# A change to a kernel

A Trainium2 kernel in raw Bass. Each change is traced through the code before it is run; then its result is given, and at the end why.

## The inputs

From the reference program:

~~~python
D_MODEL = 1024
BATCH = 1
SEQ = 256
DEPTH = 1
D_MIX = D_MODEL
HEAD_DIM = 64
RET_WIDTH = D_MIX // 2
SB_WIDTH = D_MIX - RET_WIDTH
N_RET_HEADS = RET_WIDTH // HEAD_DIM
N_SB_HEADS = SB_WIDTH // HEAD_DIM
RET_CHUNK = 128
SB_BLOCK = 128
ROPE_BASE = 10000.0
IN_COLS = 4 * RET_WIDTH + 3 * SB_WIDTH
N_KEYS = 128
N_EXPERTS = N_KEYS * N_KEYS
PEER_HEADS = 8
PEER_TOPK = 16
PEER_QDIM = 256
PEER_HALF = PEER_QDIM // 2
PEER_BLOCK = 128
EPS = 1e-6
N_ATTN_HEADS = 8
N_KV_GROUPS = 2
HEADS_PER_GROUP = N_ATTN_HEADS // N_KV_GROUPS
ATTN_WIDTH = N_ATTN_HEADS * HEAD_DIM
CONV_WIDTH = D_MODEL - ATTN_WIDTH
KV_WIDTH = N_KV_GROUPS * HEAD_DIM
N_BRANCH = 3
CMP_BLOCK = 32
CMP_STRIDE = 16
CMP_HIDDEN = 4 * HEAD_DIM
SEL_BLOCK = 64
SEL_TOPK = 16
WINDOW = 512
Q_BLOCK = 128
CONV_K = 3
D_FF = 4 * D_MODEL
IN_WIDTH = ATTN_WIDTH + 6 * KV_WIDTH + N_BRANCH * N_ATTN_HEADS + 3 * CONV_WIDTH
NEG = -1e30
FORCE_BONUS = 1e4
_drawn_inputs = setup_inputs
def setup_inputs(seed=0):
    out = dict(first_inputs(seed))
    for name, value in second_inputs(seed + 1).items():
        if name != "x":
            out[name + "_2"] = value
    return out
def setup_inputs(seed=0):
    import zlib
    import numpy as np
    out = dict(_drawn_inputs(seed))
    spreads = {}
    factors = {'g_mix_norm_2': 3.368,
     'g_q_2': 8.0,
     'g_k_2': 8.0,
     'b_cmp1_2': 8.0,
     'b_cmp2_2': 38.911,
     'g_out_2': 4.856,
     'g_ffn_norm_2': 4.425}
    for name, (base, spread) in spreads.items():
        noise = np.random.default_rng([zlib.crc32(name.encode()), seed]).standard_normal(out[name].shape)
        drawn = base * np.exp(spread * noise) if base else spread * noise
        out[name] = __import__('jax').numpy.asarray(drawn.astype(out[name].dtype))
    for name, factor in factors.items():
        out[name] = (out[name] * factor).astype(out[name].dtype)
    return out
~~~

## The kernel

This version passes the check below. Parts that the changes do not touch are left out, as marked.

~~~python
from contextlib import ExitStack
import numpy as np
import concourse.bass as bass
from concourse import mybir
ALU = mybir.AluOpType
ACT = mybir.ActivationFunctionType
AX = mybir.AxisListType
F32 = mybir.dt.float32
F32R = mybir.dt.float32r
U32 = mybir.dt.uint32
I32 = mybir.dt.int32
P = 128
NB = 2
T = NB * P
D = 1024
KC = D // P
# ... lines 17 to 19 left out
CHUNK = 512
SLOT = KC * CHUNK
PARTS = 4
PART = SLOT // PARTS
RING = 2
EPS = 1e-6
PH = 8
PK = 16
NKEY = 128
# ... lines 29 to 36 stand in the diff
CSTEP = 16
NPAIR = CMPW // 2
CF = 256
NG = 2
R = NH // NG
# ... lines 42 to 53 left out
def constants():
# ... lines 55 to 74 left out
    parts["iota"] = np.tile(np.arange(NKEY), (P, 1))
    at, out = 0, []
# ... lines 77 to 87 left out
    for h in range(NH):
        table[:, 0, h] = np.where(rel >= 0, np.exp(log_g[h] * np.maximum(rel, 0)), 0)
        table[:, 1, h] = np.exp(log_g[h] * (P + rel))
    return (table * HD ** -0.5).astype(np.float32).reshape(P, -1)
# ... lines 92 to 101 stand in the diff
)
NTH = {(k, j): n for n, (k, j, _) in enumerate(STREAM)}
def emptied():
    found, count, place = {}, {"act": 0, "dve": 0}, 0
# ... lines 106 to 111 left out
RAW = ("ada", "cmp")
SPLIT_BEFORE = [sum(k not in RAW for k, _, _ in STREAM[:n]) * PARTS for n in range(len(STREAM) + 1)]
# ... lines 114 to 116 left out
EMPTIED = emptied()
# ... lines 118 to 128 left out
def two_blocks(nc, a, out, stop=None):
    ctx = ExitStack()
    with ctx:
        def sb(name, shape, dt=F32):
            return ctx.enter_context(nc.sbuf_tensor(name, shape, dt))
        def sem(name):
            return ctx.enter_context(nc.semaphore(name))
# ... lines 136 to 147 left out
        w_lo = sb("w_lo", [P, PARTS, PART], F32R)
        csilu = sb("csilu", [P, 2, KC])
        adab = sb("adab", [12, CHUNK])
        posi = sb("posi", [P, NB], I32)
        posf = sb("posf", [P, NB])
        st = sb("st", [P, 10, 16])
        cbias = sb("cbias", [P, 2, 2])
        w2 = sb("w2", [P, 2, 2, HD])
        b2 = sb("b2", [1, 2, HD])
# ... lines 157 to 163 stand in the diff
        kcn = sb("kcn", [64, 2, HD])
        kcq = sb("kcq", [64, HD])
        kcst = sb("kcst", [64, 4])
        kcmpT = sb("kcmpT", [P, 64])
        peT = sb("peT", [P, 2, NPAIR])
        with ExitStack() as peer_only:
            a_hi = peer_only.enter_context(nc.sbuf_tensor("a_hi", [P, 4, T], F32R))
            a_lo = peer_only.enter_context(nc.sbuf_tensor("a_lo", [P, 4, T], F32R))
            peer_arena = peer_only.enter_context(nc.sbuf_tensor("peer_arena", [P, 14336], F32))
        arena = sb("arena", [P, 16384])
        ps = ctx.enter_context(nc.psum_tensor("ps", [P, 8, 512], F32))
        psf = ps[:, :, :].rearrange("p b n -> p (b n)")
        def con(name, *dims):
            lo, hi = CONST[name]
            v = const[:, lo:hi]
            return v
        ident, ones = con("ident"), con("ones")
        SHIFT, SCALE, GATE1, GATE2 = (mod[:, k, :] for k in range(4))
# ... lines 182 to 191 left out
        def heads(v):
            return v.rearrange("p b (h d) -> p b h d", d=HD)
        def every_other(v, par):
            return v.rearrange("p (h u d) -> p u h d", u=2, d=HD)[:, par, :, :]
# ... lines 196 to 206 stand in the diff
        best1 = h_flat[:, 1536:1568].rearrange("p (b n) -> p b n", b=NB)
        top = h_flat[:, 1568:1632].rearrange("p (b k n) -> p b k n", b=NB, k=2)
        best = h_flat[:, 1632:1888].rearrange("p (b h n) -> p b h n", b=NB, h=PH)
        gsum = h_flat[:, 1888:1904].rearrange("p (b h) -> p b h", b=NB)
# ... lines 211 to 213 left out
        selT = late[:, 768:1536].rearrange("p (k t) -> p k t", k=3)
        gates_dram = nc.dram_tensor("gates_by_expert", (T // 16, P, NKEY * 16), F32, kind="Internal").ap()
# ... lines 216 to 224 left out
        pT = arena[:, o + 3072:o + 4608].rearrange("p (k r t) -> p k r t", k=3, r=R)
# ... lines 226 to 233 left out
        gmix, gout, gffn = SHIFT, SCALE, GATE1
# ... lines 235 to 243 left out
        ld_const, ld_x, ld_c, ld_gain, ld_early, ld_keys, ld_gates, ld_late, ld_cmp = (
            sem(s) for s in ("ld_const", "ld_x", "ld_c", "ld_gain", "ld_early", "ld_keys", "ld_gates", "ld_late", "ld_cmp"))
        w_in_slot = [sem(f"w_in_slot{k}") for k in range(RING)]
# ... lines 247 to 251 left out
        emptied_by = {"act": sem("emptied_by_act"), "dve": sem("emptied_by_dve")}
        dve_own, act_own, pool_own = sem("dve_own"), sem("act_own"), sem("pool_own")
# ... lines 254 to 260 left out
        S = {n: sem(n) for n in names}
        gates_stored = [sem(f"gates_stored{k}") for k in range(2)]
        gates_landed = [sem(f"gates_landed{k}") for k in range(2)]
# ... lines 264 to 268 left out
        def stands(eng, kind, j):
            n = NTH[kind, j]
            if kind in RAW:
                eng.wait_ge(w_used, RAW_BEFORE[n + 1])
            else:
                eng.wait_ge(parts_used, SPLIT_BEFORE[n + 1])
        def slot_left(eng, n):
            if STREAM[n][0] in RAW:
                eng.wait_ge(w_used, RAW_BEFORE[n + 1])
            elif n in BY_POOL:
                eng.wait_ge(split_lo_pool, SPLIT_BEFORE[n + 1] - POOL0)
            else:
                eng.wait_ge(split_lo, rests(SPLIT_BEFORE[n + 1]))
# ... lines 282 to 285 left out
        def part_of(kind, raw, u, cols=CHUNK):
            if kind in ("wq", "up"):
# ... lines 288 to 290 left out
        def split_part(kind, v, u, cols=CHUNK):
            if kind in ("wq", "up"):
                return v[:, u, :].rearrange("p (k n) -> p k n", n=P)
            return v[:, u, :].rearrange("p (k n) -> p k n", n=CHUNK)[:, :, 0:cols]
        def bank_set(i):
# ... lines 296 to 321 stand in the diff
        def _(sp):
            sp.dma_start(csilu[:, 0, :], a["c"]).then_inc(ld_c, 16)
            sp.dma_start(adab[:, :], a["ada_b"]).then_inc(ld_c, 16)
            sp.dma_start(const[:, :], a["const"]).then_inc(ld_const, 16)
            sp.dma_start(x_tok[:, :, :], a["x"].rearrange("(b p) n -> p b n", p=P)).then_inc(ld_x, 16)
            sp.dma_start(posi[:, :], a["positions"].rearrange("(b p) -> p b", p=P),
                         allow_slow_non_contiguous=True).then_inc(ld_x, 16)
            def weights(n):
# ... lines 330 to 348 left out
                sp.dma_start(dst, src).then_inc(w_in_slot[n % RING], 16)
            for n in range(RING):
                weights(n)
            sp.dma_start(gain1[:, 0, :], a["gain1"].partition_broadcast(P)).then_inc(ld_gain, 16)
            sp.dma_start(gain1[:, 1, :], a["gain2"].partition_broadcast(P)).then_inc(ld_gain, 16)
            sp.dma_start(arena[:, 13312:15360], a["decay"]).then_inc(ld_early, 16)
            sp.dma_start(rgain, a["ret_gain"].partition_broadcast(P)).then_inc(ld_early, 16)
            for k, name in enumerate(("sb_q", "sb_k", "sb_out", "g_q")):
                sp.dma_start(small[:, k, :], a[name].partition_broadcast(P)).then_inc(ld_early, 16)
            sp.dma_start(small[:, 4:7, :].rearrange("p k d -> p (k d)"),
                         a["g_k"].partition_broadcast(P)).then_inc(ld_early, 16)
            sp.dma_start(peT[:, :, :], a["pe"]).then_inc(ld_cmp, 16)
            sp.dma_start(cbias[:, :, :], a["b_cmp1"]).then_inc(ld_cmp, 16)
            sp.dma_start(w2[:, :, :, :], a["w_cmp2"].rearrange("v (f p) d -> p v f d", p=P)).then_inc(ld_cmp, 16)
            sp.dma_start(b2[:, :, :], a["b_cmp2"]).then_inc(ld_cmp, 16)
            for n in range(RING, NTH["wq", RING]):
# ... lines 365 to 371 stand in the diff
                if has_down(i):
                    par, _ = ring_turn(i, 0)
# ... lines 374 to 380 stand in the diff
                    sp.dma_start(wring[:, par, :], a["peer_down"][bass.ds(i * P + LEAD * P, P), :])\
# ... lines 382 to 398 stand in the diff
                weights(n)
            for b in range(NB):
                sp.wait_ge(S["x_out"], b + 1)
                sp.dma_start(out[b * P:(b + 1) * P, :], x_tok[:, b, :]).then_inc(S["stored"], 16)
            sp.wait_ge(S["stored"], 16 * NB)
        @block.tensor
        def _(pe):
            def slot(n, inner):
                pe.wait_ge(w_in_slot[n % RING], 16 * (n // RING + 1))
                return wring[:, n % RING, :].rearrange("p (k n) -> p k n", n=inner)
            def free_banks(n):
                place = EMPTIED[n][0]
                if place >= 2:
                    who, count = BY_PLACE[place - 2]
                    pe.wait_ge(emptied_by[who], count)
                return 2 * (place % 2)
            def ada(j):
# ... lines 416 to 422 left out
            def split_landed(n, u):
                if n in BY_POOL:
                    pe.wait_ge(split_lo_pool, SPLIT_BEFORE[n] - POOL0 + u + 1)
                else:
                    pe.wait_ge(split_lo, rests(SPLIT_BEFORE[n] + u + 1))
            def token_part(kind, u, bank, cols):
                hi, lo = (split_part(kind, v, u, cols) for v in (w_hi, w_lo))
                for kk in range(2):
                    k = 2 * u + kk
                    for b in range(NB):
# ... lines 433 to 436 left out
                        mm = pe.matmul(o, hT_lo[:, k, t], hi[:, kk, :], start=False, stop=(k == KC - 1))
                mm.then_inc(parts_used, 1)
            def column_part(bank, u):
                hi, lo = (v[:, u, :].rearrange("p (k n) -> p k n", n=P) for v in (w_hi, w_lo))
                o = psf[:, bank * 512 + u * T:bank * 512 + (u + 1) * T]
                for k in range(KC):
                    pe.matmul(o, hi[:, k, :], hT_hi[:, k, :], start=(k == 0), stop=False)
                    pe.matmul(o, hi[:, k, :], hT_lo[:, k, :], start=False, stop=False)
                    mm = pe.matmul(o, lo[:, k, :], hT_hi[:, k, :], start=False, stop=(k == KC - 1))
                mm.then_inc(parts_used, 1)
            def row_part(u, first, last):
                hi, lo = (v[:, u, :].rearrange("p (s n) -> p s n", n=512) for v in (w_hi, w_lo))
                for b in range(NB):
                    t = slice(b * P, (b + 1) * P)
                    for half in range(2):
# ... lines 452 to 454 left out
                        mm = pe.matmul(o, a_lo[:, u, t], hi[:, half, :], start=False, stop=last, skip_group_check=True)
                mm.then_inc(parts_used, 1)
            def by_tokens(kind, j):
                n = NTH[kind, j]
                bank = free_banks(n)
                for u in range(PARTS):
                    split_landed(n, u)
                    token_part(kind, u, bank, width(kind, j))
            def by_columns(kind, j):
                n = NTH[kind, j]
                bank = free_banks(n)
                for u in range(PARTS):
                    split_landed(n, u)
                    column_part(bank, u)
            def turn_round(src, what):
                for k in range(what):
                    for b in range(NB):
                        at = 4 * 512 + k * T + b * P
                        mm = pe.transpose(psf[:, at:at + P], src(k, b), ident)
# ... lines 474 to 477 left out
            def head_scores(bank, b4):
                for n, (jb, ib) in enumerate(PAIRS):
                    for c in range(4):
                        lo = HD * b4
                        mm = pe.matmul(ps[:, bank + n, c * P:(c + 1) * P], kT[lo:lo + HD, c, jb * P:(jb + 1) * P],
                                       qT[lo:lo + HD, c, ib * P:(ib + 1) * P], start=True, stop=True)
                return mm
            def head_values(bank, tile, v, b4):
                for hh in range(4):
# ... lines 487 to 489 left out
                    at = 4 * HD + hh * HD
                    pe.matmul(ps[:, bank, at:at + HD], w[1], v[:, 0, col:col + HD], start=True, stop=False)
                    mm = pe.matmul(ps[:, bank, at:at + HD], w[2], v[:, 1, col:col + HD], start=False, stop=True)
# ... lines 493 to 512 left out
            pe.wait_ge(emptied_by["act"], emptied_count("win", 2))
# ... lines 514 to 524 left out
            pe.wait_ge(emptied_by["act"], emptied_count("ada", 9))
# ... lines 526 to 547 left out
            def key_scores(j):
                pe.wait_ge(emptied_by["act"], emptied_count("wq", j))
                if j >= 2:
                    pe.wait_ge(S["sub_out"], j - 1)
                for b in range(NB):
                    for i in range(4):
                        mm = pe.matmul(ps[:, 4 + 2 * (j % 2) + b, i * NKEY:(i + 1) * NKEY],
                                       qryT[:, 4 * j + i, b * P:(b + 1) * P], keys[:, 4 * j + i, :], start=True, stop=True)
                mm.then_inc(S["sub_done"], 1)
            by_columns("wq", 0)
            pe.wait_ge(ld_keys, 16)
            for j in range(1, 4):
                by_columns("wq", j)
# ... lines 561 to 567 stand in the diff
            pe.wait_ge(S["sel_ready"], NB)
            for b in range(NB):
# ... lines 570 to 583 stand in the diff
            for bank in range(4, 8):
                pe.matmul(ps[:, bank, 0:P], ones[0:1, :], con("after")[0:1, :], start=True, stop=False,
                          skip_group_check=True)
# ... lines 587 to 593 stand in the diff
                for u in range(PARTS):
                    pe.wait_ge(S["a_lo_ready"], i * PARTS + (u + 1))
                    pe.wait_ge(split_lo, rests(up + (u + 1)))
                    row_part(u, False, False)
            expert_steps(pe.Fori, expert_products)
# ... lines 599 to 601 left out
            for j in range(3):
                by_tokens("win2", j)
            pe.wait_ge(S["kv_ready"], 1)
            for v in range(2):
                for g in range(NG):
                    for b in range(NB):
                        at = 4 * 512 + (v * NG + g) * T + b * P
# ... lines 609 to 618 stand in the diff
                    for m in range(NPAIR):
                        mm = pe.matmul(psf[:, at:at + 2 * NCMP], w[:, m, f * P:(f + 1) * P], blkT[:, v, m, :],
                                       start=(m == 0), stop=(m == NPAIR - 1))
                mm.then_inc(w_used, 1)
            by_tokens("win2", 5)
# ... lines 624 to 628 left out
            pe.wait_ge(emptied_by["act"], emptied_count("win2", 5))
# ... lines 630 to 633 left out
            for g in range(NG):
# ... lines 635 to 638 left out
                mm = pe.matmul(ps[:, 0, g * HD:(g + 1) * HD], ones[0:1, :], b2[:, 1, :], start=False, stop=True)
            mm.then_inc(S["kcmp"], 1)
            copied(7)
            def scores(i):
                br, lo = i // 2, HD * (i % 2)
                for r in range(R):
                    for b in range(NB):
                        at = bank_set(i) * 512 + (r * P if b == 0 else 512 + r * T)
                        mm = pe.matmul(psf[:, at:at + (b + 1) * P], qT2[lo:lo + HD, r, b * P:(b + 1) * P],
                                       kT2[lo:lo + HD, br, r // 2, 0:(b + 1) * P], start=True, stop=True)
                mm.then_inc(S["s_done"], 1)
            def weigh(i):
                br, pt, bank = i // 2, ptile[:, i % 2, :], bank_set(i)
                pe.wait_ge(S["p_ready"], i + 1)
                for n, (jb, ib) in enumerate(PAIRS):
                    for r in range(R):
                        lo = r * P if ib == 0 else 512 + r * T + jb * P
                        at = (bank + n) * 512 + r * P
                        mm = pe.transpose(psf[:, at:at + P], pt[:, lo:lo + P], ident)
                mm.then_inc(S["pt_done"], 1)
                pe.wait_ge(S["pt_out"], i + 1)
                if i >= 2:
                    pe.wait_ge(S["o_out"], i - 1)
                for r in range(R):
# ... lines 663 to 666 left out
                    at = (R + r) * HD
                    pe.matmul(o[:, at:at + HD], pT[:, 1, r, :], v[0], start=True, stop=False)
                    mm = pe.matmul(o[:, at:at + HD], pT[:, 2, r, :], v[1], start=False, stop=True)
                mm.then_inc(S["o_done"], 1)
# ... lines 671 to 675 left out
            for b in range(NB):
                for h in range(NH):
                    lo, g = HD * (h % 2), h // R
                    at = (3 + 4 * (h % 2)) * 512 + (b * R + h // 2) * CSTEP
                    mm = pe.matmul(psf[:, at:at + CSTEP], qT2[lo:lo + HD, h // 2, b * P:(b + 1) * P],
# ... lines 681 to 691 left out
            for b in range(NB):
                for g in range(NG):
                    at = 4 * 512 + (b * NG + g) * P
                    mm = pe.transpose(psf[:, at:at + P],
# ... lines 696 to 723 left out
        def _(act):
# ... lines 725 to 735 left out
            def split(kind, j, acts=None, last=None):
                n = NTH[kind, j]
                act.wait_ge(w_in_slot[n % RING], 16 * (n // RING + 1))
                for u in range(PARTS):
                    if acts is not None:
                        if last is not None:
                            act.wait_ge(parts_used, SPLIT_BEFORE[last] + u + 1)
                        act.copy(a_hi[:, u, :], acts[:, u, :]).then_inc(S["a_hi_ready"], 1)
                    if SPLIT_BEFORE[n]:
                        act.wait_ge(parts_used, SPLIT_BEFORE[n] + u + 1 - PARTS)
                    act.copy(split_part(kind, w_hi, u, width(kind, j)),
                             part_of(kind, wring[:, n % RING, :], u, width(kind, j))).then_inc(split_hi, 1)
# ... lines 748 to 776 left out
            for j in range(7):
                if j < 6:
                    split("win", j + 1)
                b0 = pair("win", j)
                empty("win", j, proj[:, :, j * HW:(j + 1) * HW], ps[:, b0:b0 + 2, :])
                if j == 3:
                    act.wait_ge(emptied_by["act"], emptied_count("win", 3))
# ... lines 784 to 815 left out
            def take_scores(j):
                bank = 4 + 2 * (j % 2)
                act.wait_ge(S["sub_done"], j + 1)
                act.copy(score[:, :, 2 * j:2 * j + 2, :].rearrange("p b h n -> p b (h n)"), ps[:, bank:bank + 2, :])\
                    .then_inc(S["sub_out"], 1)
            for j in range(4):
                split(*(("wq", j + 1) if j < 3 else ("dn", 0)))
                b0 = pair("wq", j)
                empty("wq", j, qryT[:, 4 * j:4 * j + 4, :].rearrange("p c t -> p (c t)"),
                      psf[:, b0 * 512:b0 * 512 + 1024])
                if j >= 1:
# ... lines 827 to 847 stand in the diff
            act.sem_inc(gates_landed[0], 16)
            with act.Fori(0, T // (4 * TT)) as turn:
                for q in range(4):
# ... lines 851 to 857 stand in the diff
                    if e == 1:
                        act.wait_ge(S["spread_out"], group + 3)
                        act.dma_start(gates_dram[bass.ds(turn * 2 + u, 1), :, :].rearrange("g p n -> p (g n)"),
                                      spread[u].rearrange("p n t -> p (n t)")).then_inc(gates_stored[u], 16)
            def expert_split(i, k, up, parts, last_up=None):
                par, landed = ring_turn(i, up)
                act.wait_ge(w_in_slot[par], landed)
# ... lines 865 to 871 stand in the diff
                down, up = slot_parts(i)
                if has_down(i):
                    expert_split(i, k, 0, down)
                act.wait_ge(S["weighed"], i + 1)
# ... lines 876 to 882 stand in the diff
                                  gates_dram[:, :, bass.ds(i * (EF * 16) + 2 * EF * 16, 2 * EF * 16)]
                                  .rearrange("g p n -> p g n")).then_inc(gates_landed[(k // 2 + 1) % 2], 16)
            expert_steps(act.Fori, expert_acts)
# ... lines 886 to 888 left out
            split("win2", 0)
            h_round(6)
            def take_win2(j):
                b0, n = pair("win2", j), width("win2", j)
# ... lines 893 to 899 left out
            act.copy(kvA[64:P, :, :, 0:T - 1], kv[64:P, :, :, 1:T]).then_inc(S["kv_copied"], 1)
# ... lines 901 to 903 left out
            act.wait_ge(emptied_by["act"], emptied_count("win2", 2))
# ... lines 905 to 909 left out
            act.wait_ge(S["blk_ready"], 1)
            stands(act, "cmp", 1)
            for v in range(2):
                for f in range(2):
                    at = 6 * 512 + (2 * v + f) * 32
# ... lines 915 to 931 left out
            act.copy(kcmpT[:, :], ps[:, 3, 128:192]).then_inc(S["kct_copied"], 1)
            def exp_batch(i):
                act.wait_ge(S["s_max"], i + 1)
                for b in range(NB):
                    for r in range(R):
                        lo, n = (r * P, P) if b == 0 else (512 + r * T, T)
                        t = ptile[:, i % 2, lo:lo + n]
# ... lines 939 to 949 stand in the diff
            act.wait_ge(S["o_out"], 5)
            for b in range(NB):
                act.activation(tmp[:, b, :], h_tok[:, b, 0:HW], ACT.Square, accum_out=st[:, 0, b:b + 1])
# ... lines 953 to 963 left out
            for j in range(DFF // CHUNK + 1):
# ... lines 965 to 969 left out
                if j < DFF // CHUNK:
                    b0 = pair("up", j)
                    if j >= 2:
                        act.wait_ge(S["a_lo_ready"], (STEPS + j - 1) * PARTS)
                    empty("up", j, uT[:, j % 2, :, :].rearrange("p f t -> p (f t)"),
                          psf[:, b0 * 512:b0 * 512 + 1024], ACT.Relu)
        @block.gpsimd
        def _(pool):
            own = Chain(pool, pool_own)
            for n in BY_POOL:
                for u in range(PARTS):
                    pool.wait_ge(split_hi, SPLIT_BEFORE[n] + u + 1)
# ... lines 982 to 994 stand in the diff
                           gates_dram[:, :, 0:2 * EF * 16].rearrange("g p n -> p g n")).then_inc(ld_gates, 16)
            pool.wait_ge(S["tr_done"], 6)
            own(pool.memset(sh1[0:1, 0, :], 0.0))
            own(pool.memset(sh2[0:2, 0, :], 0.0))
            pool.wait_ge(emptied_by["act"], emptied_count("win2", 4))
# ... lines 1000 to 1005 left out
            pool.wait_ge(ld_late, 64)
            pool.wait_ge(S["u_shifted"], 64)
            pool.wait_ge(emptied_by["act"], emptied_count("win2", 5))
# ... lines 1009 to 1017 left out
        def _(dve):
# ... lines 1019 to 1022 left out
            def copy_round(r, dst):
                dve.wait_ge(S["tr_done"], r)
                dve.tensor_copy(dst, psf[:, 6 * 512:8 * 512]).then_inc(S["tr_copied_dve"], 1)
            def split(kind, j, acts=None, step=None):
                n = NTH[kind, j]
                for u in range(PARTS):
                    if acts is not None:
                        act_rest(acts, u, step)
                    dve.wait_ge(split_hi, SPLIT_BEFORE[n] + u + 1)
                    hi, lo = (split_part(kind, v, u, width(kind, j)) for v in (w_hi, w_lo))
                    dve.tensor_tensor(lo, part_of(kind, wring[:, n % RING, :], u, width(kind, j)), hi, ALU.subtract)\
                        .then_inc(split_lo, 1)
# ... lines 1035 to 1052 left out
            def norm_x(turn, sums, gain, shift=None):
                dve.wait_ge(S["sumsq"], sums)
                mean_eps(NB, D)
                dve.wait_ge(S["std"], turn)
# ... lines 1057 to 1198 left out
            for j in range(2):
                b0, cols = pair("wout", j), slice(j * CHUNK, (j + 1) * CHUNK)
# ... lines 1201 to 1233 left out
            with dve.Fori(0, PH // 2) as turn:
                dve.wait_ge(S["sub_out"], turn + 1)
# ... lines 1236 to 1273 left out
            both.finish()
            for b in range(NB):
                dve.tensor_tensor(gate[b], gate[b], gsum[:, b, :].unsqueeze(2).to_broadcast([P, PH, PK]), ALU.mult)\
                    .then_inc(S["sel_ready"], 1)
# ... lines 1278 to 1303 stand in the diff
                dve.tensor_tensor(a_lo[:, u, :], source[:, u, :], a_hi[:, u, :], ALU.subtract)\
                    .then_inc(S["a_lo_ready"], 1)
            def expert_rests(i, up, parts, source=None, step=None):
                par, _ = ring_turn(i, up)
                for u in range(PARTS):
                    if source is not None:
                        act_rest(source, u, step)
                    dve.wait_ge(split_hi, parts + (u + 1))
                    dve.tensor_tensor(w_lo[:, u, :], wring[:, par, u * PART:(u + 1) * PART], w_hi[:, u, :],
                                      ALU.subtract).then_inc(split_lo, 1)
            def expert_acts(i, k):
                down, up = slot_parts(i)
# ... lines 1316 to 1322 stand in the diff
                own(dve.tensor_tensor(h_tok[:, b, :], psf[:, 1024 * (2 + b):1024 * (3 + b)], GATE2, ALU.mult))
                dve.tensor_tensor(x_tok[:, b, :], x_tok[:, b, :], h_tok[:, b, :], ALU.add).then_inc(S["x2_ready"], 1)
            own(dve.memset(hdnT, 0.0))
# ... lines 1326 to 1328 left out
            dve.wait_ge(ld_late, 64)
            norm_x(3, 6, gmix)
# ... lines 1331 to 1336 left out
            dve.wait_ge(emptied_by["act"], emptied_count("win2", 0))
# ... lines 1338 to 1342 left out
            dve.wait_ge(emptied_by["act"], emptied_count("win2", 1))
# ... lines 1344 to 1358 left out
            ins.then_inc(S["blk_ready"], 1)
            split("win2", 4)
            dve.wait_ge(emptied_by["act"], emptied_count("win2", 2))
# ... lines 1362 to 1378 left out
            def bias_batch(i):
                pt, base = ptile[:, i % 2, :], bank_set(i) * 512
                dve.wait_ge(S["s_done"], i + 1)
                if i >= 2:
                    dve.wait_ge(S["pt_done"], i - 1)
                lo, hi = CONST["dist"]
                dist = const[:, lo:hi].rearrange("p (b s) -> p b s", b=NB)
                for b in range(NB):
                    for r in range(R):
                        at, n = (r * P, P) if b == 0 else (512 + r * T, T)
                        slope = 2.0 ** -(2 * r + i % 2 + 1)
                        ins = dve.scalar_tensor_tensor(pt[:, at:at + n], dist[:, b, 0:n], slope,
                                                       psf[:, base + at:base + at + n], ALU.mult, ALU.add)
                own(ins)
                dve.tensor_reduce(mx[:, i % 2, 0, :], pt[:, 0:512].rearrange("p (r s) -> p r s", r=R), AX.X, ALU.max,
# ... lines 1394 to 1405 stand in the diff
                    return dve.tensor_tensor(dst, src, c, ALU.mult)
                t = tmp[:, :, 0:coef.shape[2] * HD].rearrange("p b (h d) -> p b h d", d=HD)
                own(dve.tensor_tensor(t, src, c, ALU.mult))
                return dve.tensor_tensor(dst, dst, t, ALU.add)
            oh = heads(h_tok[:, :, 0:HW])
            def take_out(i):
                br, par = i // 2, i % 2
                s = sm[:, i % 2, :, :]
                own(dve.tensor_scalar(s, s, 1e-30, None, ALU.max))
                own(dve.reciprocal(s, s))
                own(dve.tensor_tensor(s, s, gatec[:, :, par::2, br + 1], ALU.mult))
                dve.wait_ge(S["o_done"], i + 1)
                own(add_branch(s, ps[:, bank_set(i) + 3, :].rearrange("p (b r d) -> p b r d", b=NB, r=R),
                               oh[:, :, par::2, :], br == 0))
                dve.sem_inc(S["o_out"], 1)
# ... lines 1421 to 1445 left out
            def compressed_weights():
                lo, hi = CONST["cmask"]
                mask = const[:, lo:hi].rearrange("p (b n) -> p b n", b=NB)
                dve.wait_ge(S["c_exp"], 1)
                dst = pcmp[:, :, :, 0:CSTEP]
                dve.tensor_tensor(dst, by_head(pcs), mask.unsqueeze(2).to_broadcast([P, NB, NH, CSTEP]), ALU.mult)\
                    .then_inc(S["c_ready"], 1)
                dve.wait_ge(S["c_ready"], 1)
                total, coef = (cst[:, k, :].rearrange("p (b h) -> p b h", b=NB) for k in (1, 2))
                own(dve.tensor_reduce(total, dst, AX.X, ALU.add))
                own(dve.tensor_scalar(total, total, 1e-30, None, ALU.max))
                own(dve.reciprocal(total, total))
                own(dve.tensor_tensor(coef, total, gatec[:, :, :, 0], ALU.mult))
                return coef
            compressed_norm()
# ... lines 1461 to 1477 stand in the diff
            dve.sem_inc(S["o_out"], 1)
            dve.wait_ge(S["sumsq"], 8)
            mean_eps(4, HW)
            dve.wait_ge(S["std"], 4)
            own(dve.reciprocal(st[:, 3, 0:4], st[:, 2, 0:4]))
            for b in range(NB):
                dve.scalar_tensor_tensor(h_tok[:, b, 0:HW], h_tok[:, b, 0:HW], st[:, 3, b:b + 1], gout[:, 0:HW],
                                         ALU.mult, ALU.mult)
                dve.scalar_tensor_tensor(h_tok[:, b, HW:D], z[:, b, Z_H:Z_H + HW], st[:, 3, 2 + b:3 + b],
                                         gout[:, HW:D], ALU.mult, ALU.mult).then_inc(S["h_ready"], 1)
# ... lines 1488 to 1490 left out
            for j in range(2):
                b0, cols = pair("wo", j), slice(j * CHUNK, (j + 1) * CHUNK)
                stands(dve, "wo", j)
                own(dve.tensor_tensor(x_tok[:, :, cols], x_tok[:, :, cols], ps[:, b0:b0 + 2, :], ALU.add))
                dve.sem_inc(emptied_by["dve"], 1)
                dve.sem_inc(S["x1_ready"], 1)
# ... lines 1497 to 1499 left out
            for j in range(DFF // CHUNK + 1):
# ... lines 1501 to 1504 left out
                if j < DFF // CHUNK:
                    t = uT[:, j % 2, :, :].rearrange("p f t -> p (f t)")
                    dve.wait_ge(emptied_by["act"], emptied_count("up", j))
# ... lines 1508 to 1563 left out
~~~

## The check

Each version is built for the chip and then run in the instruction-level simulator with its race detector on. The run must end, and the outputs must be finite and agree with the reference within bounds. A version can fail by a data race, a semaphore race, a deadlock, NaN or inf, wrong values, a read of memory that it has not written, or a refusal by the build. The simulator fills memory that was never written with NaN and refuses most reads of bytes that still belong to an earlier tile.

## Change 1, to the kernel above

~~~diff
--- before.py
+++ after.py
@@ -29,8 +29,9 @@
 NE = NKEY * NKEY
 EF = CHUNK // NKEY
 STEPS = NE // CHUNK
-LEAD = 3
-AR = LEAD + 1
+LEAD = 8
+OT = 4
+OB = 4
 TT = 8
 NCMP = 15
 CMPW = 32
@@ -92,10 +93,10 @@
 STREAM = (
     [("ada", j, "act") for j in range(4)] + [("win", j, "act") for j in range(7)]
     + [("ada", j, "act") for j in range(4, 10)] + [("wout", j, "dve") for j in range(2)]
-    + [("wq", j, "act") for j in range(4)] + [("dn", j, "act") for j in range(LEAD)]
-    + [("ada", j, "act") for j in range(10, 12)]
+    + [("wq", j, "act") for j in range(4)] + [("dn", j, "act") for j in range(LEAD - 1)]
+    + [("ada", j, "act") for j in range(10, 12)] + [("dn", LEAD - 1, "act")]
     + [x for j in range(STEPS) for x in ([("dn", j + LEAD, "act")] if j + LEAD < STEPS else []) + [("ex", j, None)]]
-    + [("win2", j, "act") for j in range(5)] + [("cmp", j, None) for j in range(2)] + [("win2", 5, "act")]
+    + [("win2", j, "act") for j in range(4)] + [("cmp", 0, None), ("win2", 4, "act"), ("cmp", 1, None)] + [("win2", 5, "act")]
     + [("wo", j, "dve") for j in range(2)]
     + [("up", 0, "act")]
     + [x for j in range(1, 8) for x in (("up", j, "act"), ("down", j - 1, None))] + [("down", 7, None)]
@@ -157,7 +158,7 @@
         topi = sb("topi", [P, NB, 2, PK], U32)
         besti1 = sb("besti1", [P, NB, PK], U32)
         besti = sb("besti", [P, NB, 2, PH, PK], U32)
-        cur = sb("cur", [P, 2, 3, TT])
+        cur = sb("cur", [P, 2, 3, OB * OT])
         gatec = sb("gatec", [P, NB, NH, 3])
         mx = sb("mx", [P, 2, NB, R])
         sm = sb("sm", [P, 2, NB, R])
@@ -196,11 +197,13 @@
         h_flat = h_tok[:, :, :].rearrange("p b n -> p (b n)")
         spare = gain1[:, :, :].rearrange("p k n -> p (k n)")
         qryT = peer_arena[:, 0:16 * T].rearrange("p (c t) -> p c t", c=16)
-        onehot = peer_arena[:, 0:4096].rearrange("p (k s t n) -> p k s t n", k=2, s=2, t=TT)
+        onehot = peer_arena[:, 0:4096].rearrange("p (k s t n) -> p k s t n", k=2, s=OB, t=OT)
         score = peer_arena[:, 4096:8192].rearrange("p (b h n) -> p b h n", b=NB, h=PH)
         gates_in = peer_arena[:, 4096:8192].rearrange("p (s g f t) -> p s g f t", s=2, g=T // 16, t=16)
         keys = peer_arena[:, 10240:12288].rearrange("p (c n) -> p c n", n=NKEY)
-        acts = peer_arena[:, 8192:12288].rearrange("p (s f t) -> p s f t", s=AR, f=EF)
+        acts = [v.rearrange("p (f t) -> p f t", f=EF) for v in
+                [peer_arena[:, 8192 + k * 1024:9216 + k * 1024] for k in range(4)]
+                + [SHIFT, SCALE, GATE1, h_flat[:, 0:1024]]]
         spread = [v.rearrange("p (n t) -> p n t", t=16) for v in (peer_arena[:, 12288:14336], spare)]
         pick = peer_arena[:, 0:4096].rearrange("p (b h i j) -> p b h i j", b=NB, h=PH, j=PK)
         sc2, cand, cand2 = (h_flat[:, k * 512:(k + 1) * 512].rearrange("p (b n) -> p b n", b=NB) for k in range(3))
@@ -296,26 +299,26 @@
             return 4 - 4 * (i % 2)
         def width(kind, j):
             return min(CHUNK, ZW - j * CHUNK) if kind == "win2" else CHUNK
-        down0, down3, out3 = NTH["dn", 0], NTH["dn", LEAD], EMPTIED[NTH["dn", LEAD]][2]
-        TURNS = (STEPS - LEAD) // AR
+        down0, down_next, out_next = NTH["dn", 0], NTH["dn", LEAD], EMPTIED[NTH["dn", LEAD]][2]
+        TURNS = (STEPS - LEAD) // LEAD
         def part0(i):
-            return i * (2 * PARTS) + SPLIT_BEFORE[down3]
+            return i * (2 * PARTS) + SPLIT_BEFORE[down_next]
         def slot_parts(i):
             if has_down(i):
                 return part0(i), part0(i) + PARTS
             return None, SPLIT_BEFORE[NTH["ex", i]]
         def ring_turn(i, up):
             if not isinstance(i, int):
-                n = down3 + up
+                n = down_next + up
                 return n % RING, i * 16 + 16 * (n // RING + 1)
             n = NTH["ex", i] if up else NTH["dn", i + LEAD]
             return n % RING, 16 * (n // RING + 1)
         def expert_steps(fori, body):
             with fori(0, TURNS) as turn:
-                for k in range(AR):
-                    body(turn * AR + k, k)
-            for i in range(TURNS * AR, STEPS):
-                body(i, i % AR)
+                for k in range(LEAD):
+                    body(turn * LEAD + k, k)
+            for i in range(TURNS * LEAD, STEPS):
+                body(i, i % LEAD)
         def has_down(i):
             return not isinstance(i, int) or i + LEAD < STEPS
         @block.sync
@@ -365,7 +368,7 @@
                 weights(n)
             sp.wait_ge(S["h_ready"], 4)
             sp.dma_start(keys.rearrange("p c n -> p (c n)"), a["keys"]).then_inc(ld_keys, 16)
-            for n in range(NTH["wq", RING], down3):
+            for n in range(NTH["wq", RING], down_next):
                 weights(n)
             def expert_slots(i, k):
                 down, up = slot_parts(i)
@@ -374,7 +377,7 @@
                     if isinstance(i, int):
                         slot_left(sp, NTH["dn", i + LEAD] - RING)
                     elif k == 0:
-                        slot_left(sp, down3 - RING)
+                        slot_left(sp, down_next - RING)
                         sp.wait_ge(split_lo, rests(down - PARTS))
                     else:
                         sp.wait_ge(split_lo, rests(down - PARTS))
@@ -382,17 +385,18 @@
                         .then_inc(w_in_slot[par], 16)
                 par, _ = ring_turn(i, 1)
                 if k == 0 and not isinstance(i, int):
-                    slot_left(sp, down3 + 1 - RING)
+                    slot_left(sp, down_next + 1 - RING)
                 sp.wait_ge(split_lo, rests(up - PARTS))
                 sp.dma_start(wring[:, par, :].rearrange("p (f n) -> p f n", n=D),
                              a["peer_up"][bass.ds(i * CHUNK, CHUNK), :].rearrange("(f p) n -> p f n", p=P))\
                     .then_inc(w_in_slot[par], 16)
-            for v, name in ((gmix, "g_mix"), (gout, "g_out"), (gffn, "g_ffn")):
-                sp.dma_start(v, a[name].partition_broadcast(P)).then_inc(ld_late, 16)
             expert_steps(sp.Fori, expert_slots)
             first_late = NTH["win2", 0]
             for n in range(first_late, first_late + RING):
                 weights(n)
+            sp.wait_ge(S["a_lo_ready"], (STEPS - 1) * PARTS)
+            for v, name in ((gmix, "g_mix"), (gout, "g_out"), (gffn, "g_ffn")):
+                sp.dma_start(v, a[name].partition_broadcast(P)).then_inc(ld_late, 16)
             sp.wait_ge(S["late_free"], 1)
             sp.dma_start(late[:, 0:3 * HW], a["conv_w"].partition_broadcast(P)).then_inc(ld_late, 16)
             for n in range(first_late + RING, len(STREAM)):
@@ -561,7 +565,7 @@
                 key_scores(j - 1)
             by_columns("dn", 0)
             key_scores(3)
-            for j in range(1, LEAD):
+            for j in range(1, LEAD - 1):
                 by_columns("dn", j)
             for j in (10, 11):
                 ada(j)
@@ -570,14 +574,15 @@
                 for k in range(3):
                     mm = pe.transpose(ps[:, 4 + b, k * P:(k + 1) * P], sel[:, b, k, :], ident)
             mm.then_inc(S["sel_turned"], 1)
-            with pe.Fori(0, T // (4 * TT)) as turn:
-                for q in range(4):
-                    group, e = turn * 4 + q, q % 2
-                    pe.wait_ge(S["onehot_ready"], group + 1)
-                    pe.wait_ge(S["spread_out"], group + 1)
-                    for t in range(TT):
-                        at = (4 + 2 * e) * 512 + t * NKEY
-                        mm = pe.matmul(psf[:, at:at + NKEY], onehot[:, 1, e, t, :], onehot[:, 0, e, t, :],
+            by_columns("dn", LEAD - 1)
+            with pe.Fori(0, T // (2 * OB * OT)) as turn:
+                for q in range(2 * OB):
+                    pe.wait_ge(S["onehot_ready"], turn * (2 * OB) + (q + 1))
+                    if q % 2 == 0:
+                        pe.wait_ge(S["spread_out"], turn * OB + (q // 2 + 1))
+                    for t in range(OT):
+                        at = (4 + 2 * (q // 2 % 2)) * 512 + (q % 2 * OT + t) * NKEY
+                        mm = pe.matmul(psf[:, at:at + NKEY], onehot[:, 1, q % OB, t, :], onehot[:, 0, q % OB, t, :],
                                        start=True, stop=True)
                     mm.then_inc(S["onehot_used"], 1)
             pe.wait_ge(S["spread_out"], 2 + T // TT)
@@ -587,7 +592,7 @@
             def expert_products(i, k):
                 down, up = slot_parts(i)
                 if has_down(i):
-                    pe.wait_ge(emptied_by["act"], i + (out3 - 2))
+                    pe.wait_ge(emptied_by["act"], i + (out_next - 2))
                     for u in range(PARTS):
                         pe.wait_ge(split_lo, rests(down + (u + 1)))
                         column_part(2 * ((EMPTIED[down0][0] + k + LEAD) % 2), u)
@@ -609,10 +614,9 @@
                         mm = pe.transpose(psf[:, at:at + P],
                                           kvdup[:, b, v, g, :, :].rearrange("p u d -> p (u d)"), ident)
             mm.then_inc(S["c_tr"], 1)
-            for j in (3, 4):
-                by_tokens("win2", j)
-            pe.wait_ge(S["blk_ready"], 1)
             for v in range(2):
+                by_tokens("win2", 3 + v)
+                pe.wait_ge(S["blk_ready"], 1)
                 w = slot(NTH["cmp", v], CF)
                 for f in range(2):
                     at = 6 * 512 + (2 * v + f) * 32
@@ -827,21 +831,23 @@
                     take_scores(j - 1)
             def down_gelu(k):
                 b0 = 2 * ((EMPTIED[down0][0] + k) % 2)
-                act.activation(acts[:, k % AR, :, :].rearrange("p f t -> p (f t)"), psf[:, b0 * 512:b0 * 512 + 1024],
+                act.activation(acts[k % LEAD].rearrange("p f t -> p (f t)"), psf[:, b0 * 512:b0 * 512 + 1024],
                                ACT.Gelu).then_inc(emptied_by["act"], 1)
             split("dn", 1)
             stands(act, "dn", 0)
             down_gelu(0)
             take_scores(3)
-            for j in range(1, LEAD):
-                if j + 1 < LEAD:
-                    split("dn", j + 1)
+            for j in range(1, LEAD - 1):
+                split("dn", j + 1)
                 stands(act, "dn", j)
                 down_gelu(j)
             for j in (10, 11):
                 empty_ada(j)
             act.wait_ge(S["score_max"], NB)
             act.activation(sel[:, :, 2, :], sel[:, :, 2, :], ACT.Exp).then_inc(S["exp_done"], 1)
+            stands(act, "dn", LEAD - 1)
+            act.wait_ge(S["sel_turned"], 1)
+            down_gelu(LEAD - 1)
             act.sem_inc(S["spread_out"], 2)
             for u in range(2):
                 act.sem_inc(gates_stored[u], 16)
@@ -851,7 +857,7 @@
                     group, e, u = turn * 4 + q, q % 2, q // 2
                     if e == 0:
                         act.wait_ge(gates_stored[u], turn * 16 + 16)
-                    act.wait_ge(S["onehot_used"], group + 3)
+                    act.wait_ge(S["onehot_used"], turn * 8 + (OB + 2 * q + 2))
                     at = (4 + 2 * e) * 512
                     act.copy(spread[u][:, :, e * TT:(e + 1) * TT],
                              psf[:, at:at + TT * NKEY].rearrange("p (t n) -> p n t", n=NKEY)).then_inc(S["spread_out"], 1)
@@ -865,7 +871,7 @@
                 for u in range(PARTS):
                     if last_up is not None:
                         act.wait_ge(parts_used, last_up + (u + 1))
-                        act.copy(a_hi[:, u, :], acts[:, k, u, :]).then_inc(S["a_hi_ready"], 1)
+                        act.copy(a_hi[:, u, :], acts[k][:, u, :]).then_inc(S["a_hi_ready"], 1)
                     act.wait_ge(parts_used, parts + (u + 1 - PARTS))
                     act.copy(w_hi[:, u, :], wring[:, par, u * PART:(u + 1) * PART]).then_inc(split_hi, 1)
             def expert_acts(i, k):
@@ -876,7 +882,8 @@
                 expert_split(i, k, 1, up, (down if has_down(i) else up) - PARTS)
                 if has_down(i):
                     act.wait_ge(parts_used, up)
-                    down_gelu((k + LEAD) % AR)
+                    act.wait_ge(S["a_lo_ready"], i * PARTS + PARTS)
+                    down_gelu((k + LEAD) % LEAD)
                 if k % 2 == 0 and not (isinstance(i, int) and i + 2 >= STEPS):
                     act.wait_ge(S["weighed"], i + 1)
                     act.dma_start(gates_in[:, (k // 2 + 1) % 2, :, :, :].rearrange("p g f t -> p g (f t)"),
@@ -939,11 +946,19 @@
                         ins = act.activation(t, t, ACT.Exp, bias=mx[:, i % 2, b, r:r + 1],
                                              accum_out=sm[:, i % 2, b, r:r + 1])
                 ins.then_inc(S["p_ready"], 1)
+            def take_turned(i):
+                act.wait_ge(S["pt_done"], i + 1)
+                if i >= 1:
+                    act.wait_ge(S["o_done"], i)
+                base = bank_set(i) * 512
+                act.copy(pT.rearrange("p k r t -> p (k r t)"), psf[:, base:base + 3 * 512]).then_inc(S["pt_out"], 1)
             exp_batch(0)
             act.wait_ge(S["c_max"], 1)
             act.activation(pcs, pcs, ACT.Exp).then_inc(S["c_exp"], 1)
+            take_turned(0)
             for i in range(1, 4):
                 exp_batch(i)
+                take_turned(i)
             act.wait_ge(S["c_tr"], 3)
             act.copy(pcT.rearrange("p b g t -> p (b g t)"), ps[:, 4, :]).then_inc(S["c_out"], 1)
             act.wait_ge(S["conv_out"], 1)
@@ -982,13 +997,13 @@
                     hi, lo = (split_part(STREAM[n][0], v, u) for v in (w_hi, w_lo))
                     pool.tensor_tensor(lo, part_of(STREAM[n][0], wring[:, n % RING, :], u), hi, ALU.subtract)\
                         .then_inc(split_lo_pool, 1)
-            with pool.Fori(0, T // (4 * TT)) as turn:
-                for q in range(4):
-                    e = q % 2
-                    pool.wait_ge(S["onehot_raw"], turn * 4 + (q + 1))
+            with pool.Fori(0, T // (2 * OB * OT)) as turn:
+                for q in range(2 * OB):
+                    e = q % OB
+                    pool.wait_ge(S["onehot_raw"], turn * (2 * OB) + (q + 1))
                     pool.tensor_tensor(onehot[:, 1, e, :, :], onehot[:, 1, e, :, :],
-                                       cur[:, e, 2, :].unsqueeze(2).to_broadcast([P, TT, NKEY]), ALU.mult)\
-                        .then_inc(S["onehot_ready"], 1)
+                                       cur[:, q // OB, 2, e * OT:(e + 1) * OT].unsqueeze(2).to_broadcast([P, OT, NKEY]),
+                                       ALU.mult).then_inc(S["onehot_ready"], 1)
             for u in range(2):
                 pool.wait_ge(gates_stored[u], 16 + 16 * (T // (4 * TT)))
             pool.dma_start(gates_in[:, 0, :, :, :].rearrange("p g f t -> p g (f t)"),
@@ -1278,26 +1293,29 @@
             dve.wait_ge(S["sel_turned"], 1)
             own(dve.tensor_copy(selT.rearrange("p k (b t) -> p k b t", b=NB),
                                 ps[:, 4:6, 0:3 * P].rearrange("p b (k t) -> p k b t", k=3)))
-            dve.sem_inc(S["onehot_used"], 2)
-            with dve.Fori(0, T // (4 * TT)) as turn:
-                for q in range(4):
-                    group, e = turn * 4 + q, q % 2
-                    dve.wait_ge(S["onehot_used"], group + 1)
-                    dve.tensor_copy(cur[:, e, :, :], selT[:, :, bass.ds(turn * (4 * TT) + q * TT, TT)])\
-                        .then_inc(S["cur_ready"], 1)
-                    dve.wait_ge(S["cur_ready"], group + 1)
+            dve.sem_inc(S["onehot_used"], OB)
+            with dve.Fori(0, T // (2 * OB * OT)) as turn:
+                for q in range(2 * OB):
+                    e, u = q % OB, q // OB
+                    dve.wait_ge(S["onehot_used"], turn * (2 * OB) + (q + 1))
+                    if e == 0:
+                        dve.tensor_copy(cur[:, u, :, :],
+                                        selT[:, :, bass.ds(turn * (2 * OB * OT) + u * OB * OT, OB * OT)])\
+                            .then_inc(S["cur_ready"], 1)
+                        dve.wait_ge(S["cur_ready"], turn * 2 + (u + 1))
                     dve.tensor_tensor(onehot[:, :, e, :, :],
-                                      con("iota").unsqueeze(1).unsqueeze(1).to_broadcast([P, 2, TT, NKEY]),
-                                      cur[:, e, 0:2, :].unsqueeze(3).to_broadcast([P, 2, TT, NKEY]), ALU.is_equal)\
-                        .then_inc(S["onehot_raw"], 1)
+                                      con("iota").unsqueeze(1).unsqueeze(1).to_broadcast([P, 2, OT, NKEY]),
+                                      cur[:, u, 0:2, e * OT:(e + 1) * OT].unsqueeze(3).to_broadcast([P, 2, OT, NKEY]),
+                                      ALU.is_equal).then_inc(S["onehot_raw"], 1)
             dve.sem_inc(S["late_free"], 1)
             def weigh(i, k):
-                act_k = acts[:, k, :, :].rearrange("p f (g t) -> p f g t", t=16)
-                gates = gates_in[:, k // 2, :, (k % 2) * EF:(k % 2 + 1) * EF, :].rearrange("p g f t -> p f g t")
-                dve.wait_ge(emptied_by["act"], i + (out3 - LEAD))
+                act_k = acts[k].rearrange("p f (g t) -> p f g t", t=16)
+                gates = gates_in[:, k // 2 % 2, :, (k % 2) * EF:(k % 2 + 1) * EF, :].rearrange("p g f t -> p f g t")
+                dve.wait_ge(emptied_by["act"], i + (out_next - LEAD))
                 if k == 0:
                     dve.wait_ge(ld_gates, 16)
-                dve.wait_ge(gates_landed[k // 2], 16 * (i // AR + 1) if isinstance(i, int) else i * (16 // AR) + (16 - 16 // AR * k))
+                landed = 16 * (i // 4 + 1) if isinstance(i, int) else i * 4 + (16 - 4 * k + 16 * (k // 4))
+                dve.wait_ge(gates_landed[k // 2 % 2], landed)
                 dve.tensor_tensor(act_k, act_k, gates, ALU.mult).then_inc(S["weighed"], 1)
             def act_rest(source, u, step):
                 dve.wait_ge(S["a_hi_ready"], step * PARTS + (u + 1))
@@ -1316,7 +1334,7 @@
                 if has_down(i):
                     expert_rests(i, 0, down)
                 weigh(i, k)
-                expert_rests(i, 1, up, acts[:, k, :, :], i)
+                expert_rests(i, 1, up, acts[k], i)
             expert_steps(dve.Fori, expert_acts)
             stands(dve, "ex", STEPS - 1)
             for b in range(NB):
@@ -1394,12 +1412,6 @@
                                   negate=True)
                 dve.tensor_reduce(mx[:, i % 2, 1, :], pt[:, 512:1536].rearrange("p (r s) -> p r s", r=R), AX.X,
                                   ALU.max, negate=True).then_inc(S["s_max"], 1)
-            def take_turned(i):
-                dve.wait_ge(S["pt_done"], i + 1)
-                if i >= 1:
-                    dve.wait_ge(S["o_done"], i)
-                base = bank_set(i) * 512
-                dve.tensor_copy(pT.rearrange("p k r t -> p (k r t)"), psf[:, base:base + 3 * 512]).then_inc(S["pt_out"], 1)
             def add_branch(coef, src, dst, fresh):
                 c = coef.unsqueeze(3).to_broadcast([P, NB, coef.shape[2], HD])
                 if fresh:
@@ -1461,17 +1473,13 @@
             bias_batch(0)
             compressed_scores()
             bias_batch(1)
-            take_turned(0)
+            coef = compressed_weights()
             dve.wait_ge(S["ret_gate"], 2)
             take_out(0)
             bias_batch(2)
-            take_turned(1)
-            coef = compressed_weights()
             take_out(1)
             bias_batch(3)
-            take_turned(2)
             take_out(2)
-            take_turned(3)
             take_out(3)
             dve.wait_ge(S["co_done"], 1)
             own(add_branch(coef, psf[:, 5 * 512:7 * 512].rearrange("p (b h d) -> p b h d", b=NB, d=HD), oh, False))
~~~

### Trace

1. Diff in order.
   - LEAD goes 3 to 8, AR is dropped, and OT and OB become 4.
   - STREAM puts dn7 after ada10/11 and swaps win2-4 with cmp0.
   - `cur` becomes [P,2,3,16], and `onehot` has four slots of 4 tokens.
   - `acts` becomes eight views: four in peer_arena, then SHIFT, SCALE, GATE1 and h_flat 0:1024.
   - The expert loop has period 8. SP loads the late gains after the experts.
   - PE runs dn7 after the sel transposes, with new one-hot counts. The win2/cmp order changes.
   - ACT gains `down_gelu(7)`, an `a_lo_ready` wait and `take_turned`.
   - Pool and DVE one-hot loops and the `gates_landed` formula change. DVE loses `take_turned` and moves `compressed_weights`.

2. Loop extents. STEPS = 16384/512 = 32. TURNS = (32-8)/8 = 3, so steps 0..23 are looped and 24..31 unrolled. At step 23 dn31 is made. `i % LEAD` gives k = 0..7 for steps 24..31, agreeing with the last writes.

3. Do the first eight dn deadlock around the RAW slots? The stream tail is dn6, ada10, ada11, dn7, dn8. `split("dn", 7)` on ACT precedes `down_gelu(6)` and needs dn7 loaded, which needs ada10 used. PE ada10 needs place-2 = dn5 emptied, which ACT did one trip earlier. So ada10 runs and the load follows. Ada11 needs dn6 emptied, and ACT reaches that next. PE dn7 needs ada10 emptied, which is done before the Exp. No cycle.

4. Bank parity. dn(k+8) has place p0+k+10, with the same parity as `EMPTIED[down0][0] + k + LEAD`. `down_gelu(7)` uses p0+7 while the true place is p0+9, the same parity. It holds.

5. Emptied counts. Let out be dn8's count: dn7 = out-1, ada11 = out-2, ada10 = out-3, dn6 = out-4, dn2 = out-8. `weigh` waits i+out-8: i=0 gives dn2, i=4 gives dn6, i=5 ada10, i=6 ada11, i=7 dn7, i=8 dn8. All are at or past dn i. PE waits i+out-2: ada11 at i=0, dn7 at i=1. Both are exact.

6. Who may still use acts[k] when step i's gelu rewrites it? ACT's own a_hi copies come earlier in the body. DVE's `weigh` and a_lo reads finish by `act.wait_ge(S["a_lo_ready"], i * PARTS + PARTS)`. DVE reaches that value using a_hi, split_hi and gates issued before this wait. The gates for step i were sent at an earlier step, or before the loop. Closed without a cycle.

7. The new homes. SHIFT, SCALE and GATE1 were last read by DVE before the normed h that feeds wq. Gelu(4) follows PE products on that h. h_flat 0:1024 holds sc2 and cand. `act.wait_ge(S["sel_turned"], 1)` follows PE's `sel_ready` wait, after DVE's selection work. acts[2] and acts[3] overlie keys 10240:12288, and PE issues key_scores(3) before dn1, so gelu(2) and gelu(3) come later.

8. Late gains. SP waits `(STEPS - 1) * PARTS` = 124, so step 30 (acts[6] = GATE1) is finished. Step 31 uses h_flat only. Four DMAs still give ld_late 64, which DVE awaits. The two weight loads issued earlier need only ex30 and ex31 splits. DVE rewrites h_tok after `stands(dve, "ex", 31)`. Closed.

9. Gates. Landed for i=8t+k is 32t+16+16(k//4) = 16(i//4+1). Buffer 0 needs 16 at steps 0/1, 32 at 4/5 and 48 at 8/9; buffer 1 needs 16 at 2/3 and 32 at 6/7. The DMA at even i fills for i+2 after `weighed` i+1, so the old contents (i-2, i-1) are consumed. Step 30 sends none.

10. Ring at k==0: dn8 replaces ada11 (w_used) and ex0 replaces dn7, each through `slot_left`. dn9 replaces dn8, waiting rests(part0(1)-4), which is dn8's parts. BY_POOL's definition is left out. The pool loop must serve the dn parts, and nothing printed contradicts it.

11. One-hot, 8 turns of 8 groups of 4 = 256 tokens. The `onehot_used` preset is 4. DVE at group g waits g+1, so group g-4 is used. At g=0..3 the preset serves, at g=4 group 0 is done, at g=63 group 59. ACT pair m waits 4+2m+2, which is both groups of the pair. PE pair m waits `spread_out` m+1 with preset 2, hence pair m-2 copied. Pair 0 uses banks 4-5, pair 1 banks 6-7, pair 2 banks 4-5 after one copy. Final 2+32 = 34 agrees.

12. `cur`: batch B rewrites slot B%2 when group 4B-4 is used, so Pool has passed batch B-2 (groups up to 4B-5). `cur_ready` waits 1, 2 in turn 0 and 15, 16 in turn 7. Shapes: selT slice [P,3,16]; one-hot operands [P,2,4,128]. onehot totals 2·4·4·128 = 4096. Growth of `cur` is 192 bytes; the total cannot be formed.

13. win2/cmp. PE runs win2-3, blk_ready, cmp0, win2-4, cmp1. DVE already issued `split("win2", 4)` after incrementing blk_ready, so win2-4 never preceded it. cmp1's load needs cmp0 used, and win2-4's load needs win2-3 split. `stands(act, "cmp", 1)` still covers both. ACT's split line for win2-4 is left out; no printed line makes cmp0 depend on it.

14. `take_turned` on ACT. Order: exp0, c exp, turn0, exp1, turn1, exp2, turn2, exp3, turn3. Turn0 needs pt_done 1, from p_ready 1. DVE gets through bias1 and `compressed_weights` (c_exp already issued), then take_out(0) on o_done 1. Turn1 needs o_done 1, exp2 needs bias2, and DVE reaches that after take_out(0). Turn3 needs o_done 3, for which PE needs o_out 1. No cycle. It reads three banks, while o goes to the fourth after `pt_out`. ACT may read PSUM and write SBUF. pT overwrite is guarded by `o_done` i. DVE work in flight during turn0 is past c_max.

15. `compressed_weights` now reads `gatec` before `dve.wait_ge(S["ret_gate"], 2)`. Is that a race? The wait used to stand ahead of it. The writer is on a left-out line. If it is ACT, it must lie before exp_batch(0): the printed ACT lines from there to the wait on o_out 5 contain no ret_gate increment, and take_out(0) needs it. `c_exp` 1 comes from a later ACT instruction, and the Trainium skill's PSUM page calls the ScalarE queue strict FIFO. p_ready relies likewise on one increment after several activations. So c_exp orders the read, provided ACT is the writer. A small doubt remains.

16. Weighing. No counted wait fails. The riskiest new access is `gatec` ahead of ret_gate, closed by `dve.wait_ge(S["c_exp"], 1)`. The next is the gelu into acts[k], closed by the a_lo_ready wait. The forecast is a pass; a data race is the likeliest alternative.

Verdict before the run: it passes the check (chance of passing: 77 in 100).

### Result

The version failed with a data race.

~~~text
RaceCondition: Single-core race (core 0)
READ(sm) without proper synchronization with prior op WRITE(sm) which is Activation instruction #652, but this READ is only synchronized with Activation instructions through #651.
Prior Instruction I-7739 : ACT Activation wait:S[s_max]>=2 out=[dt.float32@arena_set+11504:[[16384, 128], [1, 128]], dt.float32@sm_set+8:[[16, 128], [1, 1]]] in=[dt.float32@arena_set+11504:[[16384, 128], [1, 128]], dt.float32@mx_set+8:[[16, 128], [1, 1]], 1, 0] func=ActivationFunctionType.Exp 
Current Instruction I-9761 : DVE TensorScalarPtr out=[dt.float32@sm_set+8:[[16, 128], [1, 8]]] in=[dt.float32@sm_set+8:[[16, 128], [1, 8]], 0.000000000000000000000000000001] op0=AluOpType.max reverse0=False op1=AluOpType.bypass reverse1=False apply_transpose=False is_tensor_scalar_addr=False is_scalar_tensor_tensor=False is_tensor_tensor_scan=False negate_second_output=False  update:S[dve_own]++1
~~~

## Trying a fix

The message sets DVE's `tensor_scalar` on `sm_set+8`, slot 1 in `take_out(1)`, against ACT #652, the first Exp of `exp_batch(1)` (wait `s_max` 2), which writes `sm` through `accum_out`. DVE is ordered only through #651: that fits the `take_turned(0)` copy, seen through `pt_out`, PE and `o_done` 1. The DVE `take_turned(1)` used to wait `pt_done` 2 first, hence `p_ready` 2. The change moved that wait to ACT, while `take_out` touches `s` three times before waiting `o_done` i+1. Slot 0 at i=0 is covered by `c_exp`; `take_out(2)` and `take_out(3)` have the same gap. DVE must see batch i's Exps first. PE increments `o_done` i+1 after waiting `p_ready` i+1, so moving the existing wait ahead of the first `sm` access mends all calls.

~~~diff
--- before.py
+++ after.py
@@ -1424,8 +1424,8 @@
                 br, par = i // 2, i % 2
                 s = sm[:, i % 2, :, :]
+                dve.wait_ge(S["o_done"], i + 1)
                 own(dve.tensor_scalar(s, s, 1e-30, None, ALU.max))
                 own(dve.reciprocal(s, s))
                 own(dve.tensor_tensor(s, s, gatec[:, :, par::2, br + 1], ALU.mult))
-                dve.wait_ge(S["o_done"], i + 1)
                 own(add_branch(s, ps[:, bank_set(i) + 3, :].rearrange("p (b r d) -> p b r d", b=NB, r=R),
                                oh[:, :, par::2, :], br == 0))
~~~

`o_done` i+1 follows PE's `p_ready` i+1 wait, which follows every Exp of batch i, so the `sm` read is ordered in all four calls. The wait only moves over three DVE instructions that signal nothing to PE or ACT, so no count, space or cycle changes. `exp_batch(i + 2)` rewrites a slot only after `s_max` from a later `bias_batch`. The remaining risk is a second lost ordering in the left-out lines after this point. Chance of passing: 84 in 100.

The patched version passed the check.

The pass confirms that an earlier `o_done` wait closes the reported race and that it hid no second fault the check sees; the patched version was not run on a chip. It cures the fault with more order than needed: `p_ready` i+1 would do. It also holds the clamp, reciprocal and `gatec` product back until PE's transposes, ACT's `take_turned(i)` and PE's value products have finished. The change itself stays whole.

## Why change 1 failed

A read of what another engine wrote needs, ahead of it on the reading engine, a wait that can pass only after that write, directly or through other engines' waits. The rule comes from the code and the message, and the Trainium skill's overview says that engines synchronize only through semaphores. Before the change `take_turned(i)` stood ahead of `take_out(i)` on DVE and supplied that order. A chip can be harmed too: DVE may read a sum before ACT writes it, and the late write may replace the clamped or inverted value (not run).

The trace in hindsight. Step 14 went wrong. It tested the move of `take_turned` for cycles, for the PSUM banks and for the reuse of `pT`. It never listed what `dve.wait_ge(S["pt_done"], i + 1)` had protected on the engine that lost it, and `sm` was never named.

Walking DVE in its new order would have shown it: `take_out(0)`, `bias_batch(2)`, `take_out(1)`, each with the waits that stand before its first read. By the same count `take_out(2)` comes after `pt_done` 2 and `o_done` 2, and `take_out(3)` after `o_done` 3, so both were exposed too (not run alone).

Step 16's "No counted wait fails" missed that a wait with the right count can stand too late, and its choice of `gatec` as the riskiest access passed over `sm`. That `gatec` order stands unchanged in the patched version, which passed.

To carry over. When a block moves to another engine, list each wait that leaves the first engine and check every later read and write there, including small side outputs such as `accum_out` sums, against the waits that remain before it. A wait placed after the first read does not protect that read.
